# A change to a kernel

A Trainium2 kernel in Tile for eight cores. Each change is traced through the code before it is run; then its result is given, and at the end why.

## The inputs

From the reference program:

~~~python
D_MODEL = 1024
BATCH = 1
SEQ = 256
DEPTH = 2
HEAD_DIM = 64
D_MIX = D_MODEL
CONV_WIDTH = D_MIX // 2
N_CONV_GROUPS = CONV_WIDTH // HEAD_DIM
ATTN_WIDTH = D_MIX - CONV_WIDTH
N_Q_HEADS = ATTN_WIDTH // HEAD_DIM
N_KV_GROUPS = 2
Q_PER_KV = N_Q_HEADS // N_KV_GROUPS
KV_WIDTH = N_KV_GROUPS * HEAD_DIM
N_GATES = 3
CMP_LEN = 32
CMP_STRIDE = 16
CMP_HIDDEN = 256
SLC_LEN = 64
SLC_TOPK = 16
WINDOW = 512
Q_CHUNK = 32
ROPE_THETA = 500000.0
ROPE_DIM = HEAD_DIM // 4
CONV_K = 3
FFN_CONV_K = 3
D_FF = 2816
ALPHA = (2.0 * DEPTH) ** 0.25
BETA = (8.0 * DEPTH) ** -0.25
NEG = -1e30
BIG = 1e9
kernel_name = 'hymba_shortconv_nsa_convffn_deepnorm'
_drawn_inputs = setup_float32
def setup_float32(seed: int = 0) -> dict:
    key = jax.random.key(0)
    ks = jax.random.split(key, 20)
    _, in_cols = _in_split_points()
    nrm = lambda k, shape, s: jax.random.normal(k, shape, jnp.float32) * s
    L = DEPTH
    return {
        'x': nrm(ks[0], (BATCH, SEQ, D_MODEL), 1.0),
        'w_in': nrm(ks[1], (L, D_MODEL, in_cols), D_MODEL ** -0.5),
        'short_conv_w': nrm(ks[2], (L, CONV_K, CONV_WIDTH), CONV_K ** -0.5),
        'cmp_pe': nrm(ks[3], (L, 2, CMP_LEN, HEAD_DIM), 0.02),
        'cmp_w1': nrm(ks[4], (L, 2, CMP_LEN * HEAD_DIM, CMP_HIDDEN), (CMP_LEN * HEAD_DIM) ** -0.5),
        'cmp_b1': nrm(ks[5], (L, 2, CMP_HIDDEN), 0.01),
        'cmp_w2': nrm(ks[6], (L, 2, CMP_HIDDEN, HEAD_DIM), CMP_HIDDEN ** -0.5),
        'cmp_b2': nrm(ks[7], (L, 2, HEAD_DIM), 0.01),
        'head_norm_g': 1.0 + nrm(ks[8], (L, D_MIX), 0.02),
        'w_out': nrm(ks[9], (L, D_MIX, D_MODEL), BETA * D_MIX ** -0.5),
        'ln1_g': 1.0 + nrm(ks[10], (L, D_MODEL), 0.02),
        'ln1_b': nrm(ks[11], (L, D_MODEL), 0.01),
        'w_up': nrm(ks[12], (L, D_MODEL, 2 * D_FF), D_MODEL ** -0.5),
        'ffn_conv_w': nrm(ks[13], (L, FFN_CONV_K, 2 * D_FF), FFN_CONV_K ** -0.5),
        'ffn_conv_b': nrm(ks[14], (L, 2 * D_FF), 0.01),
        'w_down': nrm(ks[15], (L, D_FF, D_MODEL), BETA * D_FF ** -0.5),
        'ln2_g': 1.0 + nrm(ks[16], (L, D_MODEL), 0.02),
        'ln2_b': nrm(ks[17], (L, D_MODEL), 0.01),
    }
def setup_float32(seed=0):
    import zlib
    import numpy as np
    out = dict(_drawn_inputs(seed))
    spreads = {}
    factors = {'cmp_pe': 6.867,
     'cmp_b1': 8.0,
     'cmp_b2': 7.064,
     'head_norm_g': 5.526,
     'ln1_b': 3.385,
     'ffn_conv_b': 8.0,
     'ln2_b': 3.494}
    for name, (base, spread) in spreads.items():
        noise = np.random.default_rng([zlib.crc32(name.encode()), seed]).standard_normal(out[name].shape)
        drawn = base * np.exp(spread * noise) if base else spread * noise
        out[name] = __import__('jax').numpy.asarray(drawn.astype(out[name].dtype))
    for name, factor in factors.items():
        out[name] = (out[name] * factor).astype(out[name].dtype)
    return out
def setup_inputs():
    return {k: jnp.asarray(v).astype(jnp.bfloat16) for k, v in setup_float32(0).items()}
~~~

## The kernel

This version passes the check below. Parts that the changes do not touch are left out, as marked.

~~~python
import numpy as np
import ml_dtypes
from concourse import mybir, bass
BF = ml_dtypes.bfloat16
T, D, L, HD = 256, 1024, 2, 64
FF, FFC = 2816, 352
ALPHA = (2.0 * L) ** 0.25
NEG = -1e30
JOFF = (0, 128, 224)
def input_shard_spec():
    c8 = ("core_a", "core_b", "hbm")
    return {
# ... lines 13 to 16 left out
        "cmp_b1": (None, "core_b", "hbm"),
        "cmp_pe": (None, "core_b", None, None),
    }
def _tables():
    half = 8
    inv = 500000.0 ** (-(np.arange(half, dtype=np.float32) * 2.0 / 16))
# ... lines 23 to 25 left out
    S = np.zeros((128, T), np.float32)
    for base in (0, 64):
        for i in range(16):
            C[base + i] = cos[i % 8]
            S[base + i] = sin[i % 8]
    C1, S1 = C.copy(), S.copy()
    C1[64:], S1[64:] = 1.0, 0.0
    rope = np.stack([np.stack([C, S], 1), np.stack([C1, S1], 1)])
# ... lines 34 to 38 left out
    ident = np.eye(128, dtype=np.float32)
# ... lines 40 to 55 left out
    mats = np.concatenate(
        [inv, ident, 0.5 * ident, ALPHA * ident, 2 * ALPHA * ident, ones, rot, blk, cm, cmp.reshape(128, 128)], 1
    )
    return rope, mats
def kernel(tc, ins, outs):
    nc = tc.nc
    bf, f32 = mybir.dt.bfloat16, mybir.dt.float32
    AF, ALU, AX = mybir.ActivationFunctionType, mybir.AluOpType, mybir.AxisListType
    out = outs[0]
    rope_np, mats_np = _tables()
    rope_d = nc.inline_tensor(rope_np.astype(BF), name="rope_tab")
    mats_d = nc.inline_tensor(mats_np.astype(BF), name="mats_tab")
    rv_np = (np.arange(128)[:, None] >= 31).astype(np.float32)
    rv_d = nc.inline_tensor(rv_np, name="rowvalid_tab")
# ... lines 70 to 75 stand in the diff
        tc.sbuf_pool(name="t", bufs=1) as tp,
        tc.psum_pool(name="psb", bufs=4) as pb,
        tc.psum_pool(name="pss", bufs=4) as ps_,
    ):
        ctr = [0]
        def sb(shape, dt=bf, name=None):
            ctr[0] += 1
            return tp.tile(shape, dt, name=f"{name}_{ctr[0]}", tag=name, bufs=2)
        def big():
            return pb.tile([128, 512], f32, name="big", tag="big")
        def sml():
            return ps_.tile([128, 512], f32, name="sml", tag="sml")
        dma = nc.sync.dma_start
        mats = wp.tile([128, 10, 128], bf, name="mats")
        xt = tp.tile([128, 2, D], bf, name="xt", tag="xt", bufs=1)
        for h in range(2):
            if h == 0:
                nc.scalar.dma_start(out=mats[:, 0:2], in_=mats_d[:, 0:256].rearrange("p (a b) -> p a b", b=128))
            nc.scalar.dma_start(out=xt[:, h, :], in_=ins["x"][0, h * 128:(h + 1) * 128, :])
        invD, ident, identh, identA, ident2A, ones, rot, blk, cmask = (mats[:, i, :] for i in range(9))
        cmpm = mats[:, 9, :].rearrange("p (h c) -> p h c", h=2)
        Win = [wp.tile([128, 8, 579], bf, name=f"win{l}") for l in range(L)]
        W1 = [wp.tile([128, 16, 128], bf, name=f"w1_{l}") for l in range(L)]
        W2 = [wp.tile([128, 2, 2, 128], bf, name=f"w2_{l}") for l in range(L)]
        Wo = [wp.tile([128, 8, 128], bf, name=f"wo{l}") for l in range(L)]
        Wup = [wp.tile([128, 8, 704], bf, name=f"wup{l}") for l in range(L)]
        Wd = [wp.tile([128, 3, D], bf, name=f"wd{l}") for l in range(L)]
        def win_segs(l):
            w = ins["w_in"][l]
            segs = dict(
                q=(0, 64, 1536 + pid * 64),
# ... lines 107 to 109 left out
                vs=(448, 64, 2432 + grp * 64),
                vw=(512, 64, 2688 + grp * 64),
                g=(576, 3, 2816 + pid * 3),
                c=(320, 64, 512 + pid * 64),
                h=(384, 64, 1024 + pid * 64),
                b=(256, 64, pid * 64),
            )
            def one(n):
                d0, m, src = segs[n]
                dma(
                    out=Win[l][:, :, d0:d0 + m],
                    in_=w[:, bass.ds(src, m)].rearrange("(k p) c -> p k c", p=128),
                )
            return one
        def load_w1(l):
            dma(out=W1[l][:], in_=ins["cmp_w1"][l, 0].rearrange("(m p) h -> p m h", p=128))
        def load_w2(l):
            for a_ in range(2):
                dma(out=W2[l][:, a_, :, 0:64], in_=ins["cmp_w2"][l, a_].rearrange("(b p) d -> p b d", p=128))
        def load_wo(l):
            wo = ins["w_out"][l]
            dma(out=Wo[l][0:64], in_=wo[512:1024, :].rearrange("(r p) c -> p r c", p=64))
            dma(out=Wo[l][64:128], in_=wo[0:512, :].rearrange("(r p) c -> p r c", p=64))
        def load_wup(l, v):
            dma(
                out=Wup[l][:, :, v * FFC:(v + 1) * FFC],
                in_=ins["w_up"][l][:, bass.ds(v * FF + pid * FFC, FFC)].rearrange("(k p) c -> p k c", p=128),
            )
        def load_wd(l):
            wd = ins["w_down"][l]
            dma(out=Wd[l][:, 0:2, :], in_=wd[0:256].rearrange("(j p) c -> p j c", p=128))
            dma(out=Wd[l][32:128, 2, :], in_=wd[256:352])
        vrC = wp.tile([32, 128], bf, name="vrC")
        vrE = wp.tile([12, 128], bf, name="vrE")
        vrL = wp.tile([44, 128], bf, name="vrL")
        vrA = wp.tile([64, 128], bf, name="vrA")
        b2v = wp.tile([128, L, 64], bf, name="b2v")
        twos = wp.tile([128, 128], bf, name="twos")
        bffn = wp.tile([128, L, 2, FFC], bf, name="bffn")
        rope = wp.tile([128, 2, 2, T], bf, name="rope")
        rv = wp.tile([128, 1], f32, name="rv")
        xo = wp.tile([128, 2, 128], bf, name="xo")
        nc.gpsimd.memset(vrE[:], 0.0)
        nc.gpsimd.memset(b2v[:], 0.0)
        nc.gpsimd.memset(twos[:], 0.0)
        nc.gpsimd.memset(twos[0:1, :], 2.0)
        nc.gpsimd.memset(W2[0][:, :, :, 64:128], 0.0)
        nc.gpsimd.memset(bffn[:], 0.0)
        for l in range(L):
            nc.gpsimd.memset(Wd[l][0:32, 2, :], 0.0)
        nc.gpsimd.memset(W2[1][:, :, :, 64:128], 0.0)
        w0 = win_segs(0)
        for n in ("q", "kc", "ks", "kw"):
            w0(n)
        dma(out=mats[:, 2:], in_=mats_d[:, 256:].rearrange("p (a b) -> p a b", b=128))
        dma(out=vrC[:], in_=ins["cmp_pe"].rearrange("l o (m a) d -> (l o m) (a d)", a=2))
# ... lines 166 to 201 stand in the diff
            for n in ("q", "kc", "ks", "kw", "c", "h", "b", "vs", "vw", "g"):
                w1_(n)
            load_w1(1)
            load_w2(1)
        YT = {}
        for h in range(2):
            yt = sb([128, 8, 128], name="xT")
            for half in range(2):
                pt = pb.tile([128, 8, 128], bf, name="pt", tag="big")
                for k in range(4):
                    kk = half * 4 + k
                    nc.tensor.transpose(pt[:, k, :], xt[:, h, kk * 128:(kk + 1) * 128], ident)
                if half == 0:
                    nc.vector.tensor_copy(yt[:, 0:4, :], pt[:, 0:4, :])
                else:
                    nc.scalar.copy(yt[:, 4:8, :], pt[:, 0:4, :])
            YT[0, h] = yt
        gbt = tp.tile([128, 2, D], bf, name="gbt", tag="xt", bufs=1)
        def load_gbt():
            dma(out=gbt[:, 0, :], in_=ins["ln2_g"][1:2, :].broadcast_to([128, D]))
            dma(out=gbt[:, 1, :], in_=ins["ln2_b"][1:2, :].broadcast_to([128, D]))
        VCe = wp.tile([128, 12], f32, name="VCe")
        VCl = wp.tile([128, 44], f32, name="VCl")
        VCa = wp.tile([128, 64], bf, name="VCa")
        VCc = wp.tile([128, 32], bf, name="VCc")
        def vec_cols(src, n, dst):
            pt = pb.tile([128, 1024], bf, name="ptv", tag="big")
            nc.tensor.transpose(pt[:, 0:n], src[0:n, :], ident[0:n, 0:n])
            nc.vector.tensor_copy(dst[:], pt[:, 0:n])
        def colE(i, lo=0, hi=128):
            return VCe[lo:hi, i:i + 1]
        def colL(i):
            return VCl[:, i:i + 1]
        NORMS = {(1, 0): 0, (2, 0): 1, (1, 1): 2}
        corr = wp.tile([128, 8, 128], bf, name="corr")
        nc.gpsimd.memset(corr[:], 0.0)
        def corr_cols():
            for (w, l), i in NORMS.items():
                g0 = 32 * (w - 1) + l * 8
# ... lines 241 to 247 stand in the diff
                nc.tensor.matmul(p[:, 0:1], W1[l][:, m, :], VCc[:, l * 16 + m:l * 16 + m + 1], start=m == 0, stop=m == 15)
            t_ = wp.tile([128, 1], f32, name=f"hb{l}")
# ... lines 250 to 265 stand in the diff
                w = min(352, n - lo)
                p = big()
                for k in range(8):
                    nc.tensor.matmul(p[:, 0:w], corr[:, k, :], W[:, k, lo:lo + w], start=k == 0, stop=k == 7)
                nc.scalar.copy(t_[:, lo:lo + w], p[:, 0:w])
            return t_, chunk
        W2T = [wp.tile([128, 2, 128], bf, name=f"w2t{l}") for l in range(L)]
        dgc3 = [wp.tile([128, 3, 128], bf, name=f"dgc3_{l}") for l in range(L)]
        def prep_w2t(l):
            pt = pb.tile([128, 1024], bf, name="ptv", tag="big")
            for hh in range(2):
                nc.tensor.transpose(pt[:, hh * 128:hh * 128 + 128], W2[l][:, 0, hh, :], ident)
            nc.scalar.mul(W2T[l][:].rearrange("p a t -> p (a t)"), pt[:, 0:256], 0.5)
        def prep_dgc(l):
            for k in range(3):
                nc.scalar.activation(dgc3[l][:, k, :], ident, AF.Copy, scale=colE(2 + l * 3 + k))
        def warm(n):
            p = big()
            for _ in range(n):
                nc.tensor.matmul(p[:], ident, mats[:, 1:5, :].rearrange("p a t -> p (a t)"), start=True, stop=True)
        mk = lambda shape, dt, name: wp.tile(shape, dt, name=name)
        rx = {}
        for l in range(L):
            for h in range(2):
                rx["hid", l, h] = mk([128, 8, 8], bf, f"rxhid{l}{h}")
                rx["mx", l, h] = mk([128, 8, 128], bf, f"rxmx{l}{h}")
                rx["y1", l, h] = mk([128, 8, 128], bf, f"rxy1{l}{h}")
                rx["s1", l, h] = mk([128, 8, 3], f32, f"rxs1{l}{h}")
                rx["d", l, h] = mk([128, 8, 128], bf, f"rxd{l}{h}")
                rx["y2", l, h] = mk([128, 8, 128], bf, f"rxy2{l}{h}")
                rx["s2", l, h] = mk([128, 8, 3 if l < L - 1 else 2], f32, f"rxs2{l}{h}")
        with tc.collective(replica_groups=GROUPS, shared_outs=[t_[:] for t_ in rx.values()], sems=len(rx)) as cc:
            semof = dict(zip(rx, cc.sems))
            def gather(key, src):
                d = rx[key]
                inc = cc.remote_dma_broadcast_einops(d[:], src, remote_sem=semof[key], repeat="R p f -> S p R f")
                cc.wait_inc(semof[key], inc, acquire=[d[:]])
                return d
            def scatter(key, src):
                d = rx[key]
                inc = cc.remote_dma_broadcast_einops(d[:], src, remote_sem=semof[key], rearrange="R P S F -> S P R F")
                cc.wait_inc(semof[key], inc, acquire=[d[:]])
            Z = {}
            for l in range(L):
                z = wp.tile([128, 2 + T], bf, name=f"zc{l}")
                nc.gpsimd.memset(z[:], 0.0)
                Z["z", l] = z
                hs = wp.tile([128, 4, 128], bf, name=f"hsall{l}")
                nc.gpsimd.memset(hs[:], 0.0)
                Z["hs", l] = hs
                Z["KC", l] = wp.tile([128, 128], bf, name=f"KC{l}")
                for h in range(2):
                    q = wp.tile([128, 2, 128], bf, name=f"qz{l}{h}")
                    nc.gpsimd.memset(q[:], 0.0)
                    Z["qz", l, h] = q
                    for nm_ in ("Pc", "o", "csq", "ms1", "ms2"):
                        t_ = wp.tile([128, 128], bf, name=f"{nm_}z{l}{h}")
                        nc.gpsimd.memset(t_[:], 0.0)
                        Z[nm_, l, h] = t_
                    hx = wp.tile([128, 8], bf, name=f"hidsrc{l}{h}")
                    nc.gpsimd.memset(hx[:], 0.0)
                    Z["hid", l, h] = hx
                    u = wp.tile([128, 2, 3, 130], bf, name=f"u{l}{h}")
# ... lines 329 to 334 left out
            corrUp = {}
            ST = {}
            XS = {}
            mhalf = wp.tile([128, 1], f32, name="mhalf")
            nc.gpsimd.memset(mhalf[:], -0.5)
            def rsq(src, eps, name):
                a = sb([128, 1], f32, name=name + "a")
                nc.vector.tensor_scalar(a[:], src, eps, None, ALU.add)
# ... lines 343 to 345 left out
            def bc(ap2, n):
                return ap2.unsqueeze(1).broadcast_to([ap2.shape[0], n, ap2.shape[1]])
            X = {}
            def p_main(l, h, kind):
                Y, W = YT[l, h], Win[l]
                p = big()
# ... lines 352 to 354 left out
                else:
                    for j, c0 in enumerate((0, 128) if kind == "A" else (256, 320)):
# ... lines 357 to 362 left out
            def p_corr(l, h, kind):
# ... lines 364 to 366 left out
                st = ST[l, h]
                if kind == "V":
                    nc.tensor.matmul(p[:, 0:131], st["row"], corrIn[l][:, 448:579], start=False, stop=True, skip_group_check=True)
                else:
                    for j, c0 in enumerate((0, 128) if kind == "A" else (256, 320)):
                        nc.tensor.matmul(p[:, j * 128:j * 128 + 128], corrIn[l][:, c0:c0 + 128], st["row"], start=False, stop=j == 1, skip_group_check=True)
            def evac(l, h, dst, src):
                if l == 0:
                    nc.scalar.copy(dst, src)
                else:
                    nc.vector.tensor_tensor(dst, src, bc(ST[l, h]["R"], 2), ALU.mult)
# ... lines 378 to 382 left out
            def a_rot(l, h):
                s1 = X["s1", l, h]
                pR = sml()
                nc.tensor.matmul(pR[:, 0:256], rot, s1[:].rearrange("p a t -> p (a t)"), start=True, stop=True)
                tS = sb([128, 2, 128], name="tS")
                tC = sb([128, 2, 128], name="tC")
                tsl = slice(h * 128, (h + 1) * 128)
                nc.vector.tensor_tensor(tC[:], s1[:], rope[:, :, 0, tsl], ALU.mult)
                nc.vector.tensor_tensor(tS[:], pR[:, 0:256].rearrange("p (a t) -> p a t", a=2), rope[:, :, 1, tsl], ALU.mult)
                qk = sb([128, 2, 128], name="qk")
                nc.vector.tensor_tensor(qk[:], tC[:], tS[:], ALU.add)
                QK[l, h] = qk
                KC = Z["KC", l]
                nc.vector.tensor_copy(KC[0:64, h * 64:h * 64 + 64], qk[64:128, 0, 0::2])
                nc.vector.tensor_copy(KC[64:128, h * 64:h * 64 + 64], qk[64:128, 0, 1::2])
                q = Z["qz", l, h]
                nc.scalar.mul(q[0:64, 0, :], qk[0:64, 0, :], 0.125)
                nc.scalar.mul(q[64:128, 1, :], qk[0:64, 0, :], 0.125)
            def a_hid(l, h):
                KC = Z["KC", l]
                n, c0 = (7, 0) if h == 0 else (8, 56)
                pH = sml()
# ... lines 405 to 410 left out
                nc.vector.tensor_scalar(hx[:, 0:n], pH[:, 0:n], hb[l][:], None, ALU.add)
                nc.vector.tensor_tensor(ha[:, 0:n], hx[:, 0:n], hx[:, 0:n], ALU.mult)
                nc.vector.tensor_scalar(ha[:, 0:n], ha[:, 0:n], 0.044715, 1.0, ALU.mult, ALU.add)
                nc.vector.tensor_tensor(hz[:, 0:n], ha[:, 0:n], hx[:, 0:n], ALU.mult)
                nc.scalar.activation(ht[:, 0:n], hz[:, 0:n], AF.Tanh, scale=0.7978845608028654)
                hsrc = Z["hid", l, h]
                nc.vector.scalar_tensor_tensor(hsrc[:, 0:n], ht[:, 0:n], 1.0, hx[:, 0:n], ALU.add, ALU.mult)
                gather(("hid", l, h), hsrc[:])
            def v_fin(l, h):
# ... lines 420 to 423 left out
                if l == 0:
                    nc.scalar.copy(vb[:], pV[:, 0:128])
# ... lines 426 to 463 left out
            def scores(l, h):
# ... lines 465 to 468 left out
                for br in range(2):
                    for kb in range(h + 1):
                        d_ = pS3[:, br, kb * 128:(kb + 1) * 128]
# ... lines 472 to 516 left out
            def cmp1(l, h):
                P, q2, nm, sm, rs, gs = X["at", l, h]
                nn = 8 if h == 0 else 40
                hs = Z["hs", l]
                c0 = 0 if h == 0 else 32
                nc.vector.tensor_copy(hs[:, :, c0:c0 + 8], rx["hid", l, h][:, bass.ds(g4, 4), :])
                pC = sml()
                for hh in range(2):
                    nc.tensor.matmul(pC[:, 0:nn], q2[:, hh * 128:hh * 128 + 128], hs[:, hh, 0:nn], start=hh == 0, stop=False)
                nc.tensor.matmul(pC[:, 0:nn], ident, cmpm[:, h, 0:nn], start=False, stop=True)
                nc.vector.tensor_reduce(nm[:, 0:1], pC[:, 0:nn], AX.X, ALU.max, negate=True)
                Pc = Z["Pc", l, h]
                nc.scalar.activation(Pc[:, 0:nn], pC[:, 0:nn], AF.Exp, bias=nm[:, 0:1], accum_out=sm[:, 0:1])
                pVc = sml()
                for hh in range(2):
                    nc.tensor.matmul(pVc[:, 0:64], hs[:, 2 + hh, :], W2[l][:, 1, hh, 0:64], start=hh == 0, stop=False)
                nc.tensor.matmul(pVc[:, 0:64], twos[:], b2v[:, l, :], start=False, stop=True)
                vc = sb([128, 64], name="vc")
                nc.scalar.mul(vc[:], pVc[:, 0:64], 0.5)
                X["vc", l, h] = vc
            def cmp2(l, h):
                P, q2, nm, sm, rs, gs = X["at", l, h]
                pCT = sml()
                nc.tensor.matmul(pCT[:, 0:128], Z["Pc", l, h][:], ident, start=True, stop=True)
                PcT = sb([128, 128], name="PcT")
                nc.scalar.copy(PcT[:], pCT[:, 0:128])
                nc.vector.reciprocal(rs[:, 0:1], sm[:, 0:1])
                nc.vector.scalar_tensor_tensor(gs[:, 0:1], GT[l, h][:, 0:1], 1.0, rs[:, 0:1], ALU.add, ALU.mult)
                if h == 0:
                    nc.vector.tensor_tensor(gs[:, 0:1], gs[:, 0:1], rv[:], ALU.mult)
                X["PcT", l, h] = PcT
            def cmp3(l, h):
                gs = X["at", l, h][5]
                pO = sml()
                nc.tensor.matmul(pO[:, 0:64], X["PcT", l, h][:], X["vc", l, h][:], start=True, stop=True)
                o3 = sb([128, 64], f32, name="o3")
                nc.vector.scalar_tensor_tensor(o3[:], pO[:, 0:64], gs[:, 0:1], X["o2", l, h][:], ALU.mult, ALU.add)
                osq = sb([128, 64], name="osq")
                oss = sb([128, 1], f32, name="oss")
                nc.scalar.activation(osq[:], o3[:], AF.Square, scale=0.0625, accum_out=oss[:])
                ro = rsq(oss[:], 1e-6, "ro")
                o = Z["o", l, h]
                nc.vector.tensor_scalar(o[:, 0:64], o3[:], ro[:], 0.5, ALU.mult, ALU.mult)
            def cmp4(l, h):
                mx = X["mx", l, h]
                pX = sml()
                nc.tensor.matmul(pX[:, 0:128], Z["o", l, h][:], ident, start=True, stop=True)
                nc.vector.tensor_scalar(mx[0:64], pX[0:64, 0:128], colE(8 + l, 0, 64), None, ALU.mult)
                gather(("mx", l, h), mx[:])
            def finish_slice(which, l, h, y, yg):
                gather((f"y{which}", l, h), yg[:])
                sq = sb([128, 128], name="ysq")
                nc.vector.tensor_tensor(sq[:], y[:], y[:], ALU.mult)
                p = sml()
# ... lines 571 to 575 left out
            def stat_cols(which, l, h):
                a = rx[f"s{which}", l, h]
                ss = sb([128, 3], f32, name="ssum")
                nc.vector.tensor_reduce(ss[:], a[:].rearrange("p r s -> p s r"), AX.X, ALU.add)
                var = sb([128, 1], f32, name="var")
                nc.vector.scalar_tensor_tensor(var[:], ss[:, 0:1], ss[:, 1:2], ss[:, 2:3], ALU.mult, ALU.add)
                ve = sb([128, 1], f32, name="ve")
                nc.vector.tensor_scalar(ve[:], var[:], 0.0, 1e-5, ALU.max, ALU.add)
# ... lines 584 to 586 left out
            def lnstat(which, l, h):
                ss, ve, r = stat_cols(which, l, h)
                ms = Z[f"ms{which}", l, h]
                i2 = 2 * NORMS[which, l]
                nc.scalar.copy(ms[:, i2:i2 + 1], ss[:, 0:1])
                dr = sb([128, 2, 128], name="dr")
                nc.scalar.activation(dr[:, 1, :], ident, AF.Copy, scale=ss[:, 0:1])
                nc.vector.tensor_scalar(dr[:, 0, :], ident, r[:], None, ALU.mult)
                nc.vector.tensor_scalar(ms[:, i2 + 1:i2 + 2], ve[:], r[:], None, ALU.mult)
                rh = sb([128, 1], f32, name="rh")
                nc.vector.tensor_scalar(rh[:], r[:], 0.5, None, ALU.mult)
                return dict(ms=ms, dr=dr, r=r, rh=rh)
            def lnrows(st):
                ms, dr = st["ms"], st["dr"]
                pw = sml()
                nc.tensor.matmul(pw[:, 0:128], ms[:], ident, start=True, stop=True)
                nc.tensor.matmul(pw[:, 128:256], ones, dr[:, 0, :], start=True, stop=True)
                rr = sb([128, 256], name="rr")
                nc.scalar.copy(rr[:], pw[:, 0:256])
                st.update(row=rr[:, 0:128], R=rr[:, 128:256])
            def lnmean(st):
                pM = sml()
                nc.tensor.matmul(pM[:, 0:128], ones, st["dr"][:, 1, :], start=True, stop=True)
                Mm = sb([128, 128], name="Mm")
                nc.scalar.copy(Mm[:], pM[:, 0:128])
                st.update(M=Mm[:])
            def own_norm(which, l, st, y, scale):
# ... lines 614 to 616 left out
                nc.vector.tensor_tensor(t2[:], t1[:], st["R"], ALU.mult)
                t3 = sb([128, 128], name=f"on3{which}")
                nc.vector.tensor_scalar(t3[:], t2[:], colL(4 * (which - 1) + l), colL(4 * (which - 1) + 2 + l), ALU.mult, ALU.add)
                if scale == 1.0:
                    return t3
                t4 = sb([128, 128], name=f"on4{which}")
                nc.vector.tensor_scalar(t4[:], t3[:], scale, None, ALU.mult)
                return t4
            def outp(l, h):
                A = rx["mx", l, h]
                p = sml()
# ... lines 628 to 635 left out
                nc.scalar.copy(y[:], p[:, 0:128])
                nc.vector.tensor_scalar(yg[:], y[:], colL(0 + l), None, ALU.mult)
                finish_slice(1, l, h, y, yg)
                return y
            def up_main(l, h, v):
                Y = rx["y1", l, h]
                p = big()
                for j in range(3):
                    c0 = v * FFC + JOFF[j]
                    for k in range(8):
                        nc.tensor.matmul(p[:, j * 128:j * 128 + 128], Wup[l][:, k, c0:c0 + 128], Y[:, k, :], start=(j == 0 and k == 0), stop=False, skip_group_check=True)
                X["up", l, h, v] = p
            def up_corr(l, h, v, st):
                p = X["up", l, h, v]
                for j in range(3):
                    c0 = v * FFC + JOFF[j]
                    nc.tensor.matmul(p[:, j * 128:j * 128 + 128], corrUp[l][:, c0:c0 + 128], st["row"], start=False, stop=j == 2, skip_group_check=True)
                u = Z["u", l, h]
                nc.vector.tensor_tensor(u[:, v, :, 2:130], p[:, 0:384].rearrange("p (a t) -> p a t", a=3), bc(st["R"], 3), ALU.mult)
                if h == 0:
                    nc.scalar.copy(Z["u", l, 1][:, v, :, 0:2], u[:, v, :, 128:130])
            def up_conv(l, h, v):
                u = Z["u", l, h]
                pc = big()
                pc3 = pc[:, 0:384].rearrange("p (a t) -> p a t", a=3)
                for j in range(3):
                    for k in range(3):
                        nc.tensor.matmul(pc3[:, j, :], dgw[l][:, v, j, k, :], u[:, v, j, k:k + 128], start=k == 0, stop=False)
                    nc.tensor.matmul(pc3[:, j, :], bffn[:, l, v, JOFF[j]:JOFF[j] + 128], ones, start=False, stop=True)
                if v == 1:
                    tg = sb([128, 384], name="tg")
                    nc.scalar.activation(tg[:], pc[:, 0:384], AF.Tanh, scale=0.5)
                    ta = sb([128, 384], name="ta")
                    nc.vector.scalar_tensor_tensor(ta[:], tg[:], 1.0, pc[:, 0:384], ALU.add, ALU.mult)
                    X["ta", l, h] = ta
                else:
                    hh = sb([128, 384], name="hh")
                    nc.vector.tensor_tensor(hh[:], X["ta", l, h][:], pc[:, 0:384], ALU.mult)
                    X["hh", l, h] = hh
# ... lines 675 to 691 stand in the diff
                p = sml()
                for R in range(8):
                    nc.tensor.matmul(p[:, 0:128], ident, A[:, R, :], start=R == 0, stop=False)
                nc.tensor.matmul(p[:, 0:128], ident, XS["x1", l, h][:], start=False, stop=True)
                y = sb([128, 128], name="y2")
                yg = sb([128, 128], name="yg2")
                nc.scalar.mul(y[:], p[:, 0:128], 0.5)
                nc.vector.tensor_scalar(yg[:], y[:], colL(4 + l), None, ALU.mult)
                finish_slice(2, l, h, y, yg)
                YT[l + 1, h] = rx["y2", l, h]
                return y
            def last_down(l, h):
                A = rx["d", l, h]
                p = sml()
                for R in range(8):
                    nc.tensor.matmul(p[:, 0:128], A[:, R, :], ident, start=R == 0, stop=False)
# ... lines 708 to 712 left out
                gather(("y2", l, h), y[:])
                nc.scalar.activation(jk[:], p[:, 0:128], AF.Square, scale=0.5, accum_out=st[:, 1:2])
                gather(("s2", l, h), st[:])
            def fin_stat(l, h):
                a = rx["s2", l, h]
                ss = sb([128, 2], f32, name="ssF")
                nc.vector.tensor_reduce(ss[:], a[:].rearrange("p r s -> p s r"), AX.X, ALU.add)
                mu = sb([128, 1], f32, name="muF")
                nc.vector.tensor_scalar(mu[:], ss[:, 0:1], 1.0 / D, None, ALU.mult)
                nv = sb([128, 1], f32, name="nvF")
                nc.vector.scalar_tensor_tensor(nv[:], ss[:, 0:1], mu[:], ss[:, 1:2], ALU.mult, ALU.subtract)
                var = sb([128, 1], f32, name="varF")
                nc.vector.tensor_scalar(var[:], nv[:], -1.0 / D, 0.0, ALU.mult, ALU.max)
                r = rsq(var[:], 1e-5, "rF")
                nmr = sb([128, 1], f32, name="nmr")
                nc.vector.tensor_scalar(nmr[:], mu[:], r[:], -1.0, ALU.mult, ALU.mult)
                return mu, r, nmr
            def fin_cols(l, h, c, mu, r, nmr):
                cs = slice(c * 512, (c + 1) * 512)
                Yf = rx["y2", l, h][:].rearrange("p r c -> p (r c)")
                t1 = sb([128, 512], name="f1")
                if c == 0:
                    nc.vector.tensor_scalar(t1[:], Yf[:, cs], mu[:], r[:], ALU.subtract, ALU.mult)
                else:
# ... lines 737 to 749 stand in the diff
                        p_main(l, 0, "A")
                        a_fin(l, 0)
                        p_main(l, 1, "A")
# ... lines 753 to 780 stand in the diff
                        b_fin(l, 0)
                        v_fin(l, 0)
                        a_rot(l, 0)
                        p_main(l, 1, "B")
                        lnrows(sb_)
                        a_fin(l, 1)
                        a_hid(l, 0)
                        p_main(l, 1, "V")
                        b_fin(l, 1)
# ... lines 790 to 850 stand in the diff
                    up_corr(l, 0, 1, sa)
                    up_corr(l, 0, 0, sa)
                    up_main(l, 1, 1)
                    lnrows(sb_)
                    up_conv(l, 0, 1)
                    up_main(l, 1, 0)
                    up_corr(l, 1, 1, sb_)
# ... lines 858 to 887 stand in the diff
~~~

## The check

Each version is built for the chip and then run in the instruction-level simulator with its race detector on. The run must end, and the outputs must be finite and agree with the reference within bounds. A version can fail by a data race, a semaphore race, a deadlock, NaN or inf, wrong values, a read of memory that it has not written, or a refusal by the build. The simulator fills memory that was never written with NaN and refuses most reads of bytes that still belong to an earlier tile. Tile gives a tile its slot at its first write; tiles of one tag take their slots in the order in which the code first writes them, while other ready work may be reordered; a deadlock over slots is found when the kernel is built. The race detector takes semaphore waits and drains, with what follows from them, as order. Queue order serves between TensorE's matmuls and transposes, except in the row-tile case below; on another engine it does not order a compute instruction's write after an earlier compute instruction's read, whatever the distance. It also counts as data races, when nothing orders them, two engines on one PSUM bank and 32-partition quadrant, reads included; two matmuls from different row tiles of one tiling mode into one bank and quadrant; and two Pool instructions in which different Q7 cores both read or both write the same 16 partitions, the cores being counted from each operand's start partition. A wait on an engine's compute instruction covers its earlier compute instructions. Most reads of SBUF or PSUM bytes last written under another tensor's name are refused, padding included.

## Change 1, to the kernel above

~~~diff
--- before.py
+++ after.py
@@ -70,6 +70,7 @@
     pid = nc.sync.partition_id()
     grp = (pid >> 2) & 1
     kvi = (pid >> 1) & 1
+    g4 = ((nc.vector.partition_id() >> 2) & 1) * 4
     GROUPS = [list(range(8))]
     with (
         tc.sbuf_pool(name="w", bufs=1) as wp,
@@ -166,36 +167,39 @@
         dma(out=vrE[0:2, :], in_=ins["cmp_b1"].rearrange("l o h -> (l o) h"))
         dma(out=rope[:, 0], in_=rope_d[bass.ds(kvi, 1)].rearrange("o p a t -> p (o a) t"))
         dma(out=rope[:, 1], in_=rope_d[0])
+        load_w1(0)
         dma(out=vrE[2:8, 64:128], in_=ins["short_conv_w"].rearrange("l k c -> (l k) c"))
         dma(out=vrE[8:10, 0:64], in_=ins["head_norm_g"][:, bass.ds(512 + pid * 64, 64)])
         dma(out=vrE[8:10, 64:128], in_=ins["head_norm_g"][:, bass.ds(pid * 64, 64)])
-        load_w1(0)
         dma(out=vrE[10:12, 0:64], in_=ins["cmp_b2"][:, 0, :])
+        cw = ins["ffn_conv_w"].rearrange("l k (v f) -> (l k) v f", v=2)
+        for j in range(3):
+            dma(out=vrL[8 + 12 * j:20 + 12 * j, :], in_=cw[:, :, bass.ds(pid * FFC + JOFF[j], 128)])
+        w0("c")
+        w0("h")
+        w0("b")
+        for i, n in enumerate(("ln1_g", "ln1_b", "ln2_g", "ln2_b")):
+            dma(out=vrL[2 * i:2 * i + 2, :], in_=ins[n][:, bass.ds(pid * 128, 128)])
         load_w2(0)
-        for n in ("c", "h", "b", "vs", "vw", "g"):
-            w0(n)
+        w0("vs")
+        w0("vw")
+        w0("g")
         dma(out=b2v[0:1], in_=ins["cmp_b2"][:, 1, :].rearrange("(o l) d -> o l d", o=1))
         dma(out=rv[:], in_=rv_d[:, :])
         load_wo(0)
         dma(out=xo[:], in_=ins["x"][0, :, bass.ds(pid * 128, 128)].rearrange("(h p) c -> p h c", p=128))
-        for i, n in enumerate(("ln1_g", "ln1_b", "ln2_g", "ln2_b")):
-            dma(out=vrL[2 * i:2 * i + 2, :], in_=ins[n][:, bass.ds(pid * 128, 128)])
-        cw = ins["ffn_conv_w"].rearrange("l k (v f) -> (l k) v f", v=2)
-        for j in range(3):
-            dma(out=vrL[8 + 12 * j:20 + 12 * j, :], in_=cw[:, :, bass.ds(pid * FFC + JOFF[j], 128)])
+        load_wup(0, 0)
         for i, n in enumerate(("ln1_g", "ln1_b", "ln2_g", "ln2_b")):
             dma(out=vrA[16 * i:16 * i + 16, :], in_=ins[n].rearrange("l (k p) -> (l k) p", p=128))
+        load_wup(0, 1)
         for l in range(L):
             dma(
                 out=bffn[0:1, l],
                 in_=ins["ffn_conv_b"][l:l + 1].rearrange("o (v f) -> o v f", v=2)[:, :, bass.ds(pid * FFC, FFC)],
             )
+        load_wd(0)
         def hold(elem, dep):
             nc.gpsimd.tensor_copy(elem, dep)
-        def loads_ffn(l, dep):
-            hold(Wup[l][0:1, 0, FFC:FFC + 1], dep)
-            load_wup(l, 1)
-            load_wup(l, 0)
         def loads_next(dep):
             hold(Win[1][0:1, 0, 0:1], dep)
             w1_ = win_segs(1)
@@ -241,7 +245,6 @@
                 nc.vector.tensor_scalar(corr[:, :, 2 * i], VCa[:, g0:g0 + 8], -1.0, None, ALU.mult)
                 nc.vector.tensor_copy(corr[:, :, 2 * i + 1], VCa[:, g0 + 16:g0 + 24])
         hb = []
-        dgw = []
         def prep_bias(l):
             p = sml()
             for m in range(16):
@@ -250,16 +253,14 @@
             nc.vector.tensor_tensor(t_[:], p[:, 0:1], colE(l), ALU.add)
             hb.append(t_)
         VCw = wp.tile([128, 3, L, 3, 2], bf, name="VCw")
-        def prep_dg(l):
-            t_ = wp.tile([128, 2, 3, 3, 128], bf, name=f"dgw{l}")
-            for v in (1, 0):
-                nc.vector.tensor_tensor(
-                    t_[:, v],
-                    ident.unsqueeze(1).unsqueeze(1).broadcast_to([128, 3, 3, 128]),
-                    VCw[:, :, l, :, v].unsqueeze(3).broadcast_to([128, 3, 3, 128]),
-                    ALU.mult,
-                )
-            dgw.append(t_)
+        dgw = [wp.tile([128, 2, 3, 3, 128], bf, name=f"dgw{l}") for l in range(L)]
+        def prep_dg(l, v, j):
+            nc.gpsimd.tensor_tensor(
+                dgw[l][:, v, j],
+                ident.unsqueeze(1).broadcast_to([128, 3, 128]),
+                VCw[:, j, l, :, v].unsqueeze(2).broadcast_to([128, 3, 128]),
+                ALU.mult,
+            )
         def prep_corr(W, n, name):
             t_ = wp.tile([128, n], bf, name=name)
             def chunk(lo):
@@ -675,17 +676,17 @@
             def dn_part(l, h):
                 hh = X["hh", l, h]
                 ys = sb([128, 8, 128], name="ys")
-                for half in range(2):
-                    p = big()
-                    for s_ in range(4):
-                        S = half * 4 + s_
+                for qd in range(4):
+                    p = sml()
+                    for s_ in range(2):
+                        S = qd * 2 + s_
                         for j in range(3):
                             nc.tensor.matmul(p[:, s_ * 128:s_ * 128 + 128], Wd[l][:, j, S * 128:S * 128 + 128], hh[:, j * 128:j * 128 + 128], start=j == 0, stop=j == 2)
-                    d_ = ys[:, half * 4:half * 4 + 4, :].rearrange("p s t -> p (s t)")
-                    if half == 0:
-                        nc.vector.tensor_copy(d_, p[:])
+                    d_ = ys[:, qd * 2:qd * 2 + 2, :].rearrange("p s t -> p (s t)")
+                    if qd % 2 == 0:
+                        nc.vector.tensor_copy(d_, p[:, 0:256])
                     else:
-                        nc.scalar.copy(d_, p[:])
+                        nc.scalar.copy(d_, p[:, 0:256])
                 scatter(("d", l, h), ys[:])
             def down(l, h):
                 A = rx["d", l, h]
@@ -737,13 +738,11 @@
                     nc.scalar.activation(t1[:], Yf[:, cs], AF.Identity, bias=nmr[:], scale=r[:])
                 t2 = sb([128, 512], name="f2")
                 nc.vector.tensor_tensor(t2[:], t1[:], gbt[:, 0, cs], ALU.mult)
-                t3 = sb([128, 512], name="f3")
+                t3 = sb([128, 512], name=f"f3{h}{c}")
                 nc.vector.tensor_tensor(t3[:], t2[:], gbt[:, 1, cs], ALU.add)
                 dma(out=out[0, h * 128:(h + 1) * 128, cs], in_=t3[:])
             y1, y2 = {}, {}
-            g4 = ((nc.vector.partition_id() >> 2) & 1) * 4
             EN = mybir.EngineType
-            cups = []
             with tc.manual_schedule(engines={EN.Pool, EN.PE, EN.SP}):
                 for l in range(L):
                     if l == 0:
@@ -753,28 +752,31 @@
                         a_fin(l, 1)
                         vec_cols(vrC, 32, VCc)
                         a_rot(l, 0)
-                        vec_cols(vrE, 12, VCe)
+                        a_rot(l, 1)
                         prep_bias(0)
                         a_hid(l, 0)
-                        a_rot(l, 1)
+                        vec_cols(vrE, 12, VCe)
                         a_hid(l, 1)
                         prep_dgc(0)
-                        prep_w2t(0)
                         for h in range(2):
                             p_main(l, h, "B")
                             b_fin(l, h)
+                        vec_cols(vrL, 44, VCl)
+                        nc.vector.tensor_copy(VCw[:].rearrange("p a b c d -> p (a b c d)"), VCl[:, 8:44])
+                        for j in range(3):
+                            prep_dg(0, 1, j)
+                        prep_w2t(0)
                         for h in range(2):
                             p_main(l, h, "V")
                             v_fin(l, h)
                     else:
-                        sa = ST[l, 0] = lnstat(2, l - 1, 0)
-                        sb_ = ST[l, 1] = lnstat(2, l - 1, 1)
                         hold(Wo[1][0:1, 0, 0:1], sb_["r"][0:1, 0:1])
                         load_wo(1)
+                        load_wup(1, 0)
                         load_wup(1, 1)
-                        load_wup(1, 0)
                         for kind in "ABV":
                             p_main(l, 0, kind)
+                        cin(352)
                         lnrows(sa)
                         a_fin(l, 0)
                         p_main(l, 1, "A")
@@ -790,61 +792,57 @@
                         a_rot(l, 1)
                         v_fin(l, 1)
                         a_hid(l, 1)
+                    scores(l, 0)
                     conv(l, 0)
-                    scores(l, 0)
+                    scores(l, 1)
                     conv(l, 1)
-                    scores(l, 1)
                     convn(l, 0)
                     pt(l, 0)
                     convn(l, 1)
+                    if l == 0:
+                        for j in range(3):
+                            prep_dg(0, 0, j)
+                    else:
+                        hold(Wd[1][0:1, 0, 0:1], rx["hid", 1, 1][0:1, 0, 0:1])
+                        load_wd(1)
+                    cmp1(l, 0)
                     pv(l, 0)
-                    cmp1(l, 0)
                     convm(l, 0)
                     pt(l, 1)
                     cmp2(l, 0)
+                    warm(1)
+                    cmp1(l, 1)
+                    cmp3(l, 0)
                     convm(l, 1)
                     pv(l, 1)
-                    cmp3(l, 0)
+                    cmp2(l, 1)
                     if l == 0:
-                        loads_ffn(0, rx["hid", 0, 1][0:1, 0, 0:1])
-                        load_wd(0)
-                    else:
-                        hold(Wd[1][0:1, 0, 0:1], rx["hid", 1, 1][0:1, 0, 0:1])
-                        load_wd(1)
-                        load_gbt()
-                    cmp1(l, 1)
+                        vec_cols(vrA, 64, VCa)
+                        corr_cols()
+                    corrUp[l], cup = prep_corr(Wup[l], 704, f"cup{l}")
                     warm(1)
                     cmp4(l, 0)
-                    cmp2(l, 1)
+                    cmp3(l, 1)
+                    warm(2)
+                    cup(0)
+                    cmp4(l, 1)
                     if l > 0:
                         for h in range(2):
                             lnmean(ST[l, h])
                             XS[l, h] = own_norm(2, l - 1, ST[l, h], y2[h], 1.0)
-                    else:
-                        vec_cols(vrL, 44, VCl)
-                        nc.vector.tensor_copy(VCw[:].rearrange("p a b c d -> p (a b c d)"), VCl[:, 8:44])
-                        vec_cols(vrA, 64, VCa)
-                        corr_cols()
-                    cmp3(l, 1)
-                    corrUp[l], cup = prep_corr(Wup[l], 704, f"cup{l}")
-                    if l == 0:
-                        warm(2)
-                    else:
-                        cup(0)
-                    cmp4(l, 1)
-                    if l == 0:
-                        cup(0)
-                        prep_dg(0)
-                        prep_dg(1)
-                    else:
-                        warm(4)
                     y1[0] = outp(l, 0)
+                    cup(352)
                     y1[1] = outp(l, 1)
-                    cup(352)
                     sa = lnstat(1, l, 0)
                     sb_ = lnstat(1, l, 1)
                     if l == 0:
                         loads_next(sb_["r"][0:1, 0:1])
+                        for v in (1, 0):
+                            for j in range(3):
+                                prep_dg(1, v, j)
+                    else:
+                        hold(gbt[0:1, 0, 0:1], sb_["r"][0:1, 0:1])
+                        load_gbt()
                     up_main(l, 0, 1)
                     up_main(l, 0, 0)
                     lnrows(sa)
@@ -858,30 +856,31 @@
                     up_corr(l, 1, 0, sb_)
                     up_conv(l, 0, 0)
                     up_conv(l, 1, 1)
-                    up_conv(l, 1, 0)
-                    dn_part(l, 0)
                     for h, st in enumerate((sa, sb_)):
                         lnmean(st)
                         XS["x1", l, h] = own_norm(1, l, st, y1[h], 2 * ALPHA if l == 0 else 1.0)
+                    up_conv(l, 1, 0)
+                    dn_part(l, 0)
                     dn_part(l, 1)
                     if l == 0:
                         corrIn[1], cin = prep_corr(Win[1], 579, "cin1")
                         y2[0] = down(l, 0)
+                        sa = ST[1, 0] = lnstat(2, 0, 0)
                         prep_dgc(1)
-                        cin(0)
-                        y2[1] = down(l, 1)
-                        cin(352)
                         prep_bias(1)
                         prep_w2t(1)
+                        y2[1] = down(l, 1)
+                        sb_ = ST[1, 1] = lnstat(2, 0, 1)
+                        cin(0)
                     else:
                         warm(2)
                         last_down(l, 0)
-                        warm(4)
+                        warm(2)
                         last_down(l, 1)
             with tc.manual_schedule(engines={EN.Pool, EN.DVE, EN.Activation, EN.SP}):
                 f0 = fin_stat(L - 1, 0)
                 fin_cols(L - 1, 0, 0, *f0)
+                fin_cols(L - 1, 0, 1, *f0)
                 f1 = fin_stat(L - 1, 1)
-                fin_cols(L - 1, 0, 1, *f0)
                 fin_cols(L - 1, 1, 0, *f1)
                 fin_cols(L - 1, 1, 1, *f1)
~~~

### Trace

1. The diff, hunk by hunk.
- `g4` moves from just before the schedule to the top; it is a DVE register value.
- The load section is reordered on SP. `load_w1(0)` and the `vrL` loads move earlier, and Win[0] segments c, h, b now stand before `load_w2(0)`. `load_wup(0, ·)` and `load_wd(0)` join the unconditional loads. `loads_ffn` goes.
- `dgw` becomes a list of two tiles made up front. `prep_dg(l, v, j)` runs on Pool over [128,3,128].
- `dn_part`: two `big` halves become four `sml` quarters of 256 columns.
- `f3` becomes four tags, `f300` to `f311`. `cups` goes.
- Layer 0 start: `a_rot(l, 1)` and `prep_bias(0)` now stand before `vec_cols(vrE, 12, VCe)`. `vec_cols(vrL)`, the `VCw` copy and three `prep_dg` calls come before V.
- Layer 1 start: the `lnstat` calls leave, the Wup order swaps, `cin(352)` enters.
- Middle: scores/conv/cmp order, `vec_cols(vrA)`, `corr_cols`, `cup`, and the `gbt` load with a hold.
- Tail: `own_norm` earlier, `lnstat(2, 0, ·)` after each `down`, `fin_cols(…, 0, 1)` before `fin_stat(…, 1)`.

2. `g4`. Its printed reader is `bass.ds(g4, 4)` in `cmp1`, on a `nc.vector.tensor_copy`. The value still comes from `nc.vector.partition_id()` and exists before `cmp1` is called. Closed.

3. Loads. Does dropping the hold let `load_wup(0, ·)` write over something live? `Wup[0]` is its own tile in pool `w`, and its readers are `up_main` and `prep_corr`, both traced later. `Wd[0]`: the Pool memset covers [0:32, 2], while the DMAs cover [:, 0:2] and [32:128, 2], which is disjoint and complete. `vrL` rows: 0–7 from four loads of 2, then 8–19, 20–31, 32–43 for j = 0, 1, 2; that is all 44. `vrE` rows: 0–1, 2–7 in columns 64:128, 8–9 in both halves, 10–11 in columns 0:64, with the memset filling the rest before. All precede their `vec_cols`. Closed.

4. `prep_dg` on Pool. Operands are `ident` (SBUF), `VCw` (SBUF) and `dgw` (SBUF); none is PSUM, which the Trainium skill's PSUM page forbids to GpSimd. Shapes: `VCw[:, j, l, :, v]` is [128,3], unsqueezed to [128,3,1] and broadcast to [128,3,128]; `dgw[l][:, v, j]` is [128,3,128]. Values: `VCw` column j·12 + l·6 + k·2 + v matches row 8 + 12j + (l·3+k)·2 + v of `vrL`. For j=0, l=0, v=1 the columns are 1, 3, 5; for j=2, l=1, v=0 they are 30, 32, 34. Both agree with `(l k) v`.
All Pool operands here start at partition 0, so each Q7 core keeps its own 16 partitions in consecutive instructions. The `VCw` copy is written above the first call. All six (v, j) pairs of layer 0 are written before `up_conv(0, …)`, and all six of layer 1 after `loads_next`. Closed.

5. `dn_part`. S = qd·2 + s_ runs 0,1 / 2,3 / 4,5 / 6,7; `ys[:, qd*2:qd*2+2, :]` is 256 columns and `p[:, 0:256]` matches. The second group's `start` clears the bank's bits after the first group has finished its three matmuls, so no partial sum is lost. Each quarter's `sml` slot is freed by its copy. Closed.

6. Start of layer 0. Who writes `VCe` before `prep_bias(0)` reads it? The new order is:
`vec_cols(vrC, 32, VCc)`, `a_rot(l, 0)`, `a_rot(l, 1)`, `prep_bias(0)`, `a_hid(l, 0)`, `vec_cols(vrE, 12, VCe)`, `a_hid(l, 1)`.
`prep_bias(0)` multiplies `W1[0]` with `VCc` columns 0 to 15, which `vec_cols(vrC…)` has written, so the matmuls are sound. It then issues
`nc.vector.tensor_tensor(t_[:], p[:, 0:1], colE(l), ALU.add)`
and `colE(0)` is `VCe[0:128, 0:1]`.

7. Writers of `VCe` among the printed lines: `VCe = wp.tile([128, 12], f32, name="VCe")` only declares it. The one write is `nc.vector.tensor_copy(dst[:], pt[:, 0:n])` inside `vec_cols(vrE, 12, VCe)`. In the old order that call stood directly before `prep_bias(0)`; now it stands two calls after it. There is no memset of `VCe`.

8. Could the scheduler put the write first all the same? Dependences come from the access history as the code is traced. When the add is traced there is no earlier write, so no read-after-write edge exists. The later copy becomes a write after that read and is ordered behind it. DVE is outside this schedule's listed engines, so it may be reordered where work is ready, but that write-after-read edge forbids moving the copy ahead. The add therefore reads 128 × 4 bytes that nobody has written under this name. The tile does not even have a slot by a first write at that moment.

9. Would it be harmless if it ran? `hb[0]` would hold NaN from the fill. `a_hid` adds it (`hb[l][:]`) to every hidden unit, and it would be gathered to all cores. The read itself comes first and is an access to unwritten memory, so NaN downstream is only a consequence.

10. Layer 1 repeats? `prep_bias(1)` reads `colE(1)` near the end of layer 0, long after `vec_cols(vrE…)`. `prep_dgc(0)` reads `colE(2..4)` after the new position. `cmp4` reads `colE(8, …)` later still. Only `prep_bias(0)` is exposed.

11. Layer 1 start, PSUM slots: `p_main(1, 0, ·)` for A, B, V takes three of four `big` slots, and `cin(352)` takes the fourth and frees it with its `nc.scalar.copy`, which depends on nothing held by the other three. Then `a_fin` can release A before `p_main(l, 1, "A")`. The body of `a_fin` is left out, so this is settled only as far as `cin`. `cin(0)` is traced at the end of layer 0, so both chunks are written before the corrections.

12. Middle: `corr_cols` needs `VCa`, written by `vec_cols(vrA…)` just before it, and `cup(0)` comes later. `cmp1(l, 1)` now precedes `cmp3(l, 0)`: `vc` has two buffers, one per half, so X["vc", l, 0] survives. `hs` columns 32:40 are written after `cmp1(l, 0)` read `hs`, and Tile orders that.

13. Tail: `gbt` shares the one `xt` slot; the hold is its first write and comes after the transposes of `xt`, and the DMAs then overwrite the held element. `lnstat(2, 0, 0)` takes a `dr` buffer after `lnmean` of the layer 0 statistics has read its own; two buffers suffice for the two halves. `f3` grows from 2 to 8 buffers of 1 KiB, 6 KiB more per partition; the total cannot be formed from the printed lines.

14. Weighing: the one certain fault is the add in `prep_bias(0)`, met at the start of layer 0 on every schedule, since no edge brings `VCe` before it. The forecast is a failure by a read of memory that was never written.

Verdict before the run: it reads memory that it has not written, or goes out of bounds (chance of passing: 3 in 100).

### Result

The version read memory that it had not written, or went out of bounds.

~~~text
concourse.bass_interp.WorkerFailure: Worker process crashed during simulation: 1 (exit code 1), 2 (exit code 1), 3 (exit code 1), 4 (exit code 1), 5 (exit code 1), 6 (exit code 1), 7 (exit code 1), 8 (exit code 1)
Worker 1 raised RuntimeError: Attempt to read data for sbuf tensor VCe_217 (id: 33) accessed memory that's uninitialized
(The other workers' errors are in this exception's `raised`, and on stderr.)
~~~

## Trying a fix

Steps 6 to 8 found this fault. The tensor `VCe_217` in worker 1's message is `VCe`, whose column 0 `prep_bias(0)` reads through `colE(l)` before `vec_cols(vrE, 12, VCe)` writes it. The write must be traced before `prep_bias(0)`, which must itself stay ahead of `a_hid(l, 0)`.

~~~diff
--- before.py
+++ after.py
@@ -754,7 +754,7 @@
                         a_rot(l, 0)
                         a_rot(l, 1)
+                        vec_cols(vrE, 12, VCe)
                         prep_bias(0)
                         a_hid(l, 0)
-                        vec_cols(vrE, 12, VCe)
                         a_hid(l, 1)
                         prep_dgc(0)
~~~

The copy into `VCe` is now traced before the add, so the add waits for it; `a_hid` still finds `hb[0]`. Both `a_rot` calls stay early, as the change wanted. The moved transpose takes one `big` slot that its own copy frees, and no tile is added. The remaining risk is a second fault hidden until now, in the left-out bodies or in the reordered middle and tail. None shows in the printed lines. Chance of passing: 85 in 100.

The patched version passed the check.

The run confirms that writing `VCe` before `prep_bias(0)` cures the fault, and that no second fault lay behind it in the simulator; the patched version was not run on a chip. It gives up the late place of `vec_cols(vrE, 12, VCe)`: the add waits again for that transpose and so for all `vrE` loads. Moving `prep_bias(0)` and `a_hid(l, 0)` below the call gives this same order of calls, so it is no second way out.

## Why change 1 failed

The deciding rule, that unwritten memory may as a rule not be read, comes from the check. Before the change the traced order protected the add: `vec_cols(vrE, 12, VCe)` stood directly before `prep_bias(0)`, which gave the read an earlier write to wait for. A chip would be harmed too (not run): by the code, the add would take whatever bytes lie in column 0 of `VCe`, and `a_hid` adds the sum to the hidden units that are gathered to all cores.

The trace in hindsight. The forecast was right. Steps 6 to 8 decided it, and they hold.

Step 13 counts rightly in "grows from 2 to 8 buffers of 1 KiB, 6 KiB more": `f3{h}{c}` gives four tags with `bufs=2`, so 8 buffers of 512 bf16 values, 1 KiB each, 8 KiB against 2 KiB. The total that it left open fits, since the patched version keeps these tiles and passed.

Step 11 rested on the left-out body of `a_fin`. The version crashed in the simulation, so it had been built and no deadlock over slots was found there; the patched version keeps those lines and passed.

To carry over. When a change reorders calls, list every tile each moved helper reads, including those behind small accessors such as `colE`, and check that the writes of the bytes it reads are still traced earlier.
